# A change to a kernel

A Trainium2 kernel in Tile. Each change is traced through the code before it is run; then its result is given, and at the end why.

## The inputs

From the reference program:

~~~python
D_MODEL = 1024
BATCH = 1
SEQ = 1024
DEPTH = 1
N_META = 16
BLOCK = 128
MLA_HEADS = 8
QK_NOPE = 64
QK_ROPE = 32
V_HEAD = 64
Q_LORA = 256
KV_LORA = 128
ROPE_THETA = 10000.0
MLA_WIDTH = MLA_HEADS * V_HEAD
CONV_CH = 512
CONV_K = 31
CONV_WIDTH = CONV_CH
MIX_WIDTH = MLA_WIDTH + CONV_WIDTH
IN_COLS = 2 * CONV_CH + Q_LORA + KV_LORA + QK_ROPE
N_KEYS = 128
N_EXPERTS = N_KEYS * N_KEYS
PEER_HEADS = 8
PEER_DK = 128
PEER_DK_HALF = PEER_DK // 2
PEER_TOPK = 16
PEER_CHUNK = 128
NORM_EPS = 1e-6
kernel_name = "hymba_conformer_mla_peer_block"
_drawn_inputs = setup_inputs
def setup_inputs(seed: int = 0) -> dict:
    key = jax.random.key(seed)
    ks = jax.random.split(key, 24)
    f32 = jnp.float32
    L, D = DEPTH, D_MODEL
    def nrm(k, shape, scale):
        return jax.random.normal(k, shape, f32) * scale
    def gain(k, shape):
        return 1.0 + 0.02 * jax.random.normal(k, shape, f32)
    return {
        "x": jax.random.normal(ks[0], (BATCH, SEQ, D), f32),
        "meta": nrm(ks[1], (N_META, D), 1.0),
        "g_mix_norm": gain(ks[2], (L, D)),
        "w_in": nrm(ks[3], (L, D, IN_COLS), D ** -0.5),
        "g_q": gain(ks[4], (L, Q_LORA)),
        "w_uq": nrm(ks[5], (L, Q_LORA, MLA_HEADS * (QK_NOPE + QK_ROPE)), Q_LORA ** -0.5),
        "g_kv": gain(ks[6], (L, KV_LORA)),
        "w_ukv": nrm(ks[7], (L, KV_LORA, MLA_HEADS * (QK_NOPE + V_HEAD)), KV_LORA ** -0.5),
        "conv_w": nrm(ks[8], (L, CONV_K, CONV_CH), CONV_K ** -0.5),
        "conv_b": nrm(ks[9], (L, CONV_CH), 0.02),
        "g_conv_ln": gain(ks[10], (L, CONV_CH)),
        "b_conv_ln": nrm(ks[11], (L, CONV_CH), 0.02),
        "g_out_attn": gain(ks[12], (L, MLA_WIDTH)),
        "g_out_conv": gain(ks[13], (L, CONV_WIDTH)),
        "w_out": nrm(ks[14], (L, MIX_WIDTH, D), MIX_WIDTH ** -0.5),
        "g_ffn_norm": gain(ks[15], (L, D)),
        "peer_wq": nrm(ks[16], (L, D, PEER_HEADS * PEER_DK), D ** -0.5),
        "peer_keys": nrm(ks[17], (L, PEER_HEADS, 2, N_KEYS, PEER_DK_HALF), PEER_DK_HALF ** -0.5),
        "peer_u": nrm(ks[18], (L, N_EXPERTS, D), D ** -0.5),
        "peer_v": nrm(ks[19], (L, N_EXPERTS, D), (PEER_HEADS * PEER_TOPK) ** -0.5),
        "g_final": gain(ks[20], (D,)),
    }
def setup_inputs(seed=0):
    import zlib
    import numpy as np
    out = dict(_drawn_inputs(seed))
    spreads = {}
    factors = {'g_mix_norm': 2.895,
     'g_q': 5.579,
     'g_kv': 3.195,
     'conv_b': 2.904,
     'g_conv_ln': 13.796,
     'b_conv_ln': 14.235,
     'g_out_attn': 18.566,
     'g_out_conv': 18.527,
     'g_ffn_norm': 32.546,
     'g_final': 8.832}
    for name, (base, spread) in spreads.items():
        noise = np.random.default_rng([zlib.crc32(name.encode()), seed]).standard_normal(out[name].shape)
        drawn = base * np.exp(spread * noise) if base else spread * noise
        out[name] = __import__('jax').numpy.asarray(drawn.astype(out[name].dtype))
    for name, factor in factors.items():
        out[name] = (out[name] * factor).astype(out[name].dtype)
    return out
~~~

## The kernel

This version passes the check below. Parts that the changes do not touch are left out, as marked.

~~~python
import itertools
import math
from contextlib import ExitStack
from types import SimpleNamespace
import numpy as np
import concourse.bass as bass
import concourse.tile as tile
from concourse import mybir
from concourse._compat import with_exitstack
from concourse.masks import make_identity
F32 = mybir.dt.float32
F32R = mybir.dt.float32r
BF = mybir.dt.bfloat16
F16 = mybir.dt.float16
I32 = mybir.dt.int32
U32 = mybir.dt.uint32
AF = mybir.ActivationFunctionType
OP = mybir.AluOpType
AX = mybir.AxisListType
PSUM = bass.MemoryType.PSUM
DRAM = bass.MemoryType.DRAM
P = 128
D = 1024
KD = D // P
S = 1024
NM = 16
T = S + NM
NC = S // P
CH = 512
CK = 31
QL = 256
H = 8
DQ = 96
DN = 64
DR = 32
HF = DR // 2
DV = 64
LAT = 416
NK = 128
TK = 16
EPS = 1e-6
BIG = 3.0e38
BLOCKS = [(0, 1, 0, 8), (1, 1, 0, 4), (2, 2, 0, 2), (4, 4, 0, 1),
          (0, 1, 8, 8), (1, 1, 4, 4), (2, 1, 2, 3), (3, 1, 2, 2), (4, 1, 1, 2), (5, 3, 1, 1), (8, 8, 0, 1)]
NCAND = sum(na * nb for _, na, _, nb in BLOCKS)
NC1 = sum(na * nb for _, na, _, nb in BLOCKS[:4])
HB = 1
SC = [(0, 128), (128, 128), (256, 256), (512, 256), (768, 256)]
WMAX = max(n for _, n in SC)
NW = WMAX // P
TC = 260
SETS = [[-1, 0, 1], [2, 3, 4], [5, 6, 7]]
WT = 512
ORDER = "B1 C1 S1 B2 C2 T1 S2 B3 C3 T2 S3 B4 X0 C4 T3 E0 E1 Y0 S4 T4 E2 N0 E3 U3 G32 D0"
RATE = 1.1
CONV_POOL = [3]
GATHER = [0, 1, 2, 3]
DENSE = [4, 5, 6, 7]
ND = len(DENSE) * P
WRAW = 8
WRAW0 = 5
WS = 4
CSPLIT = 640
NG = 4
NPR = 5
TG = 32
TH = 8
GSCALE = 2.0 ** 14
STB = 3
ALP = [1, 3]
GEB = 3
UB = (4, 3)
XB = "c"
HACC = 1
RP = ['f', 'a', 'o']
PGT = "bs"
RSQRT_MAGIC = float(0x5F3759DF - 2 ** 22 - 2 ** 30)
@with_exitstack
def trunk_kernel(ctx, tc, x, meta, g_mix, w_ab, w_lat, g_q, w_uq, g_kv, w_ukv, conv_w, conv_b,
                 g_ln, b_ln, g_out, w_out, g_ffn, wq, keys, u_tab, v_tab, u_t, g_fin, cs, out):
    nc = tc.nc
    V, A, G, PE = nc.vector, nc.scalar, nc.gpsimd, nc.tensor
    RW = dict(reuse_waits="tile")
    const = ctx.enter_context(tc.tile_pool(name="const", bufs=1))
    dram = ctx.enter_context(tc.tile_pool(name="dram", bufs=1, space=DRAM))
    banks = {}
    def bank(name, shape=(P, 512), tag="c"):
        pool, n, t = banks[tag]
        return pool.tile(list(shape), F32, name=name, tag=t, bufs=n)
    def open_banks(pool, **tags):
        banks.update({t: (pool, n, t) for t, n in tags.items()})
    def bank_b(name, shape=(P, 512)):
        return bank(name, shape, "b")
    h_d = [dram.tile([P, D], F32, name=f"h_d{c}") for c in range(NC)]
    xn_d = [dram.tile([P, D], F32, name=f"xn_d{c}") for c in range(NC)]
    g_d = dram.tile([NK // NG, P, ND // TG, NG * TG], F32, name="g_d")
    q_d = [dram.tile([DQ, H, P], F32, name=f"q_d{c}") for c in range(NC)]
    k_d = [dram.tile([DQ, H, P], F32, name=f"k_d{c}") for c in range(NC)]
    v_d = [dram.tile([P, H, DV], F32, name=f"v_d{c}") for c in range(NC)]
    y_d = [dram.tile([P, CH], F32, name=f"y_d{c}") for c in range(NC)]
    km_d = dram.tile([DQ, H, NM], F32, name="km_d")
    vm_d = dram.tile([NM, H, DV], F32, name="vm_d")
    ident = const.tile([P, P], F32, name="ident")
    make_identity(nc, ident)
    ident_b = const.tile([P, P], BF, name="ident_b")
    V.tensor_copy(ident_b, ident)
    mask_b = const.tile([P, P], BF, name="mask_b")
    G.memset(mask_b, 0.0)
    G.affine_select(out=mask_b, in_=mask_b, pattern=[[-1, P]], compare_op=OP.is_ge, fill=-1e30,
                    base=0, channel_multiplier=1)
    iota_c = const.tile([P, NCAND, 8], F16, name="iota_c")
    G.iota(iota_c, pattern=[[1, NCAND], [0, 8]], base=0, channel_multiplier=0, allow_small_or_imprecise_dtypes=True)
    def load(pool, ap, shape, name):
        t = pool.tile(shape, F32, name=name)
        nc.sync.dma_start(t, ap)
        return t
    def load_bcast(t, ap):
        nc.sync.dma_start(t, bass.AP(tensor=ap.tensor, offset=ap.offset, ap=[[0, P], [1, t.shape[-1]]]))
        return t
    def rsqrt(ss, n, width, name):
        p = ss.shape[0]
        t = const.tile([P, 3, width], F32, name=name, tag=f"rs{width}", bufs=6)
        m, y, w = t[:p, 0], t[:p, 1], t[:p, 2]
        V.tensor_scalar(m, ss, -0.5 / n, -0.5 * EPS, op0=OP.mult, op1=OP.add)
        V.tensor_scalar(y.bitcast(I32), m.bitcast(I32), -0.5, RSQRT_MAGIC, op0=OP.mult, op1=OP.add)
        for _ in range(3):
            if width == 1:
                V.tensor_scalar(w, y, y, m, op0=OP.mult, op1=OP.mult)
            else:
                V.tensor_tensor(w, y, y, op=OP.mult)
                V.tensor_tensor(w, w, m, op=OP.mult)
            V.scalar_tensor_tensor(y, w, 1.5, y, op0=OP.add, op1=OP.mult)
        return y
    pow_c = const.tile([P, 2, 2], F32, name="pow_c")
    G.memset(pow_c[:, 0], EPS)
    G.memset(pow_c[:, 1], -0.5)
    def rsqrt_p(ms, name):
        p, w = ms.shape
        G.tensor_tensor(ms, ms, pow_c[:p, 0, :w], op=OP.add)
        G.tensor_tensor(ms, ms, pow_c[:p, 1, :w], op=OP.pow)
        return ms
    def sumsq(src, name, p=P, scale=1.0, pool=const):
        n = src.shape[-1]
        junk = pool.tile([P, D], BF, name=name + "j", tag="junk", bufs=1)
        ss = const.tile([P, 1], F32, name=name, tag="ss", bufs=8)
        A.activation(junk[:p, :n], src, AF.Square, accum_out=ss[:p], scale=scale)
        return ss[:p]
    def inv_rms(src, name):
        n = src.shape[-1]
        if name[0] in RP:
            return rsqrt_p(sumsq(src, name[0] + "s" + name[1:], P, n ** -0.5), name)
        return rsqrt(sumsq(src, name[0] + "s" + name[1:]), n, 1, name[0] + "r" + name[1:])
    def transpose_to(dst, src, m):
        PE.transpose(dst, src, ident[:m, :m])
    def split_w(pool, ap, shape, name, bufs, eng):
        nk, n = shape
        raw = pool.tile([P, WT], F32, name=name + "r", tag="wraw", bufs=4)
        hi = pool.tile([P, WT], F32R, name=name + "h", tag="whi", bufs=bufs)
        lo = pool.tile([P, WT], F32R, name=name + "l", tag="wlo", bufs=bufs)
        r, hh, ll = [t[:, :nk * n].rearrange("p (k n) -> p k n", n=n) for t in (raw, hi, lo)]
        nc.sync.dma_start(r, ap)
        A.activation(hh, r, AF.Copy)
        eng.tensor_tensor(ll, r, hh.bitcast(F32), op=OP.subtract)
        return hh, ll
    def load_w(pool, ap, shape, name):
        t = pool.tile([P, WT], F32, name=name, tag="wraw", bufs=dim.wraw)
        r = t.rearrange("p (k n) -> p k n", n=shape[1])[:, :shape[0]]
        nc.sync.dma_start(r, ap)
        return r
    def mm3(dst, lhs, rhs, first, last):
        for j, (l, r) in enumerate(((lhs[0], rhs[0]), (lhs[0], rhs[1]), (lhs[1], rhs[0]))):
            PE.matmul(dst, l, r, start=first and j == 0, stop=last and j == 2)
    def to_T(src, m, XT, c0, k0=0, nk=KD, bank=bank):
        for b in range(0, nk, 4):
            n = min(4, nk - b)
            tp = bank("tp")
            for j in range(n):
                transpose_to(tp[:, j * P:j * P + m], src[:m, (b + j) * P:(b + j + 1) * P], m)
            tv = tp.rearrange("p (k t) -> p k t", t=P)[:, :n, :m]
            if not isinstance(XT, (list, tuple)):
                A.activation(XT[:, k0 + b:k0 + b + n, c0:c0 + m], tv, AF.Copy)
                continue
            A.activation(XT[0][:, k0 + b:k0 + b + n, c0:c0 + m], tv, AF.Copy)
            V.tensor_tensor(XT[1][:, k0 + b:k0 + b + n, c0:c0 + m], tv,
                            XT[0][:, k0 + b:k0 + b + n, c0:c0 + m].bitcast(F32), op=OP.subtract)
    def col0(j):
        return 0 if j < 0 else NM + j * P
    def rows(j):
        return NM if j < 0 else P
    def phase_a():
        ax_ctx, aw_ctx = ExitStack(), ExitStack()
        ps_a = ExitStack()
        psa = ps_a.enter_context(tc.tile_pool(name="psa", bufs=1, space=PSUM, **RW))
        open_banks(psa, ac=2, ab=2, ap=3, aq=1)
        al = al_ctx.enter_context(tc.tile_pool(name="al", bufs=1, **RW))
        pj = al_ctx.enter_context(tc.tile_pool(name="pj", bufs=1, **RW))
        ax = ax_ctx.enter_context(tc.tile_pool(name="ax", bufs=1, **RW))
        aw = aw_ctx.enter_context(tc.tile_pool(name="aw", bufs=1, **RW))
        def r4(name):
            return al.tile([P, D], F32, name=name, tag="late", bufs=2)
        XT = [ax.tile([P, KD, T], F32R, name=f"hn{i}") for i in range(2)]
        gmix = load_bcast(aw.tile([P, D], F32, name="gmix"), g_mix)
        lats = {}
        def norm_in(j):
            m = rows(j)
            xt = r4(f"x{j}")
            nc.sync.dma_start(xt[:m], meta if j < 0 else x[j * P:(j + 1) * P])
            r = rsqrt_p(sumsq(xt[:m], f"xs{j}", m, D ** -0.5, al), f"xr{j}")
            V.scalar_tensor_tensor(xt[:m], xt[:m], r, gmix[:m], op0=OP.mult, op1=OP.mult)
            to_T(xt, m, XT, col0(j), bank=lambda n: bank(n, tag="ab"))
        def latent(si, js):
            pl = [bank(f"lat{j}", tag="ap") for j in js]
            for k in range(KD):
                w = split_w(aw, w_lat[:, k:k + 1], (1, LAT), f"wl{si}_{k}", WS, G)
                for i, j in enumerate(js):
                    c0, m = col0(j), rows(j)
                    mm3(pl[i][:m, :LAT], (XT[0][:, k, c0:c0 + m], XT[1][:, k, c0:c0 + m]),
                        (w[0][:, 0], w[1][:, 0]), k == 0, k == KD - 1)
            for i, j in enumerate(js):
                lats[j] = pj.tile([P, LAT], F32, name=f"l{j}", tag="lat", bufs=NC + 1)
                A.activation(lats[j][:rows(j)], pl[i][:rows(j), :LAT], AF.Copy)
        def project(j):
            m = rows(j)
            l = lats[j]
            ss = pj.tile([P, 2], F32, name=f"ls{j}", tag="ls", bufs=2)
            junk = al.tile([P, D], BF, name=f"lj{j}", tag="junk", bufs=1)
            A.activation(junk[:m, :QL], l[:m, :QL], AF.Square, accum_out=ss[:m, 0:1], scale=QL ** -0.5)
            A.activation(junk[:m, :P], l[:m, QL:QL + P], AF.Square, accum_out=ss[:m, 1:2], scale=P ** -0.5)
            r = rsqrt_p(ss[:m], f"lq{j}")
            V.tensor_scalar(l[:m, :QL], l[:m, :QL], r[:, 0:1], None, op0=OP.mult)
            V.tensor_scalar(l[:m, QL:QL + P], l[:m, QL:QL + P], r[:, 1:2], None, op0=OP.mult)
            tp = bank(f"lt{j}", tag="aq")
            for b in range(3):
                transpose_to(tp[:, b * P:b * P + m], l[:m, b * P:(b + 1) * P], m)
            lT = pj.tile([P, 3, P], F32, name=f"lT{j}", tag="lT", bufs=2)
            A.activation(lT[:, :, :m], tp.rearrange("p (k t) -> p k t", t=P)[:, :3, :m], AF.Copy)
            cst = pj.tile([P, DR], F32, name=f"cst{j}", tag="cst", bufs=2)
            nc.sync.dma_start(cst[:m], cs[col0(j):col0(j) + m])
            def rope(dst, src, nh):
                co = cst[:m, None, :HF].broadcast_to([m, nh, HF])
                sn = cst[:m, None, HF:].broadcast_to([m, nh, HF])
                t = pj.tile([P, 4, H, HF], F32, name="rt", tag="rt", bufs=1)
                x1, x2 = src[:, :, :HF], src[:, :, HF:]
                tt = [t[:m, q, :nh] for q in range(4)]
                V.tensor_tensor(tt[0], x1, co, op=OP.mult)
                V.tensor_tensor(tt[1], x2, sn, op=OP.mult)
                V.tensor_tensor(tt[2], x2, co, op=OP.mult)
                V.tensor_tensor(tt[3], x1, sn, op=OP.mult)
                V.tensor_tensor(dst[:, :, :HF], tt[0], tt[1], op=OP.subtract)
                V.tensor_tensor(dst[:, :, HF:], tt[2], tt[3], op=OP.add)
            def headsT(src, dst_d, name):
                ht = pj.tile([DQ, H, P], F32, name=name, tag="hT", bufs=2)
                for b in range(2):
                    tq = bank("tq", tag="ap")
                    for q in range(4):
                        transpose_to(tq[:DQ, q * P:q * P + m], src[:m, 4 * b + q], m)
                    A.activation(ht[:, 4 * b:4 * b + 4, :m], tq.rearrange("p (k t) -> p k t", t=P)[:DQ, :, :m], AF.Copy)
                nc.scalar.dma_start(dst_d, ht[:, :, :m])
            kf = pj.tile([P, H, DQ], F32, name=f"kf{j}", tag="qk", bufs=2)
            vt = pj.tile([P, H, DV], F32, name=f"vt{j}", tag="vt", bufs=1)
# ... lines 261 to 266 left out
            kr = pj.tile([P, 1, DR], F32, name=f"kr{j}", tag="kr", bufs=1)
# ... lines 268 to 271 left out
            if j >= 0:
                qf = pj.tile([P, H, DQ], F32, name=f"qf{j}", tag="qk", bufs=2)
# ... lines 274 to 280 left out
        def conv_v(b, c0, n, acc):
            for k in range(CK):
                hv = hist[b][:, NM + c0 + k:NM + c0 + k + n]
                if k == 0:
                    V.tensor_scalar(acc, hv, cw[:, b, 0:1], cb[:, b:b + 1], op0=OP.mult, op1=OP.add)
                else:
                    V.scalar_tensor_tensor(acc, hv, cw[:, b, k:k + 1], acc, op0=OP.mult, op1=OP.add)
        def conv_g(b, c0, n, acc, pool):
            acc2 = pool.tile([P, n], F32, name=f"odd{b}_{c0}", tag=f"odd{n}", bufs=1)
            for k in range(CK):
# ... lines 291 to 296 left out
                else:
                    tmp = pool.tile([P, n], F32, name=f"ct{b}_{k}", tag=f"ct{n}", bufs=2 if c0 else 4)
# ... lines 299 to 301 left out
        def conv_ln(j, accs):
# ... lines 303 to 305 left out
            st = al.tile([P, 8], F32, name=f"st{j}", tag="st", bufs=2)
# ... lines 307 to 327 left out
        A.activation(wukv, wukv, AF.Copy, scale=gkv[:, 0:1])
# ... lines 329 to 335 left out
        gln = load_bcast(al.tile([P, CH], F32, name="gln"), g_ln)
        bln = load_bcast(al.tile([P, CH], F32, name="bln"), b_ln)
        goc = load_bcast(al.tile([P, CH], F32, name="goc"), g_out[CH:])
        hist = [al.tile([P, 30 + T], F32, name=f"hist{b}") for b in range(4)]
# ... lines 340 to 342 left out
        for b in range(4):
            ws = [[split_w(aw, w_ab[4 * half + b, :, kk:kk + 4], (4, P), f"w{b}_{half}_{kk}", WS, G) for kk in (0, 4)]
                  for half in range(2)]
            for q in range(0, T, TC):
# ... lines 347 to 354 left out
                sg = aw.tile([P, TC], F32, name=f"sg{b}_{q}", tag="sg", bufs=2)
                A.activation(sg, pp[1][:, :TC], AF.Sigmoid)
                V.tensor_tensor(hist[b][:, 30 + q:30 + q + TC], pp[0][:, :TC], sg, op=OP.mult)
            a0 = al.tile([P, P], F32, name=f"first{b}")
# ... lines 359 to 366 left out
        late = al_ctx.enter_context(tc.tile_pool(name="late", bufs=1, **RW))
# ... lines 368 to 371 left out
        for b in range(4):
            a = (late if b in CONV_POOL else al).tile([P, S - P], F32, name=f"acc{b}")
# ... lines 374 to 382 left out
    def attend_first():
        qt = bp.tile([DQ, H, P], F32, name="qt0")
        nc.sync.dma_start(qt, q_d[0])
        kh = bp.tile([DQ, H, P], F32, name="kh0")
        nc.sync.dma_start(kh, k_d[0])
        vh = bp.tile([P, H, DV], F32, name="vh0")
        nc.sync.dma_start(vh, v_d[0])
        sm = bp.tile([P, H, NM], F32, name="sm0")
        t = bp.tile([P, 5, H], F32, name="ast0")
        oa = bp.tile([P, H, DV], F32, name="oa0")
# ... lines 393 to 397 left out
        for h0 in range(0, H, 4):
# ... lines 399 to 403 left out
            pr = bp.tile([P, 4, P], F32, name=f"pr0_{h0}", tag="pr", bufs=2)
            A.activation(pr, s, AF.Copy)
            m = bp.tile([P, 4], F32, name=f"mx0_{h0}", tag="mx", bufs=2)
# ... lines 407 to 417 left out
            pT = bp.tile([P, 4, P], F32, name=f"pT0_{h0}", tag="pT", bufs=2)
# ... lines 419 to 424 left out
    def attend(si):
        s0, n = SC[si]
        nt, t0 = n // P, s0 // P
        pms, st, oa, qT = [], [], [], []
        for j in range(nt):
            qt = bp.tile([DQ, H, P], F32, name=f"qT{si}_{j}", tag="qT", bufs=dim.nw)
# ... lines 431 to 435 left out
            sm = bp.tile([P, H, NM], F32, name=f"sm{si}_{j}", tag="sm", bufs=dim.nw)
            A.activation(sm, bm[:, :P].rearrange("p (h k) -> p h k", k=NM), AF.Copy)
            t = bp.tile([P, 5, H], F32, name=f"ast{si}_{j}", tag="ast", bufs=dim.nw)
            V.tensor_reduce(t[:, 0], sm, axis=AX.X, op=OP.max)
            pms.append(sm)
            st.append(t)
            oa.append(bp.tile([P, H, DV], F32, name=f"oa{si}_{j}", tag="oa", bufs=dim.nw))
        for h in range(H):
            kh = bp.tile([DQ, dim.nk, P], F32, name=f"kh{si}_{h}", tag="kh", bufs=2)
            if h % 2 == 0:
                vh2 = bp.tile([P, dim.nk, 2, DV], F32, name=f"vh{si}_{h}", tag="vh", bufs=2)
            for c in range(t0 + nt):
                nc.sync.dma_start(kh[:, c], k_d[c][:, h])
                if h % 2 == 0:
                    nc.sync.dma_start(vh2[:, c], v_d[c][:, h:h + 2])
            vh = vh2[:, :, h % 2]
            for j in range(nt):
                nb = t0 + j + 1
                pieces = [(b, min(nb, b + 4)) for b in range(0, nb, 4)]
                t = st[j]
                mx = bp.tile([P, 4], F32, name=f"mx{si}_{h}_{j}", tag="mx", bufs=4)
                sp = []
                for i, (b, e) in enumerate(pieces):
                    s = bank(f"sp{si}_{h}_{j}_{i}", tag="s")
                    PE.matmul(s[:, :(e - b) * P], qT[j][:, h], kh[:, b:e].rearrange("p c t -> p (c t)"),
                              start=True, stop=e < nb)
                    if e == nb:
                        PE.matmul(s[:, (nb - 1 - b) * P:(nb - b) * P], ident_b, mask_b, start=False, stop=True)
                    w = (e - b) * P
                    pr = bp.tile([P, min(4, dim.nk) * P], F32, name=f"pr{si}_{h}_{j}_{i}", tag="pr", bufs=NPR)
                    A.activation(pr[:, :w], s[:, :w], AF.Copy)
                    V.tensor_reduce(mx[:, i:i + 1], pr[:, :w], axis=AX.X, op=OP.max)
                    sp.append(pr)
# ... lines 469 to 474 left out
                for i, (b, e) in enumerate(pieces):
# ... lines 476 to 481 left out
                    pT = bp.tile([P, min(4, dim.nk), P], F32, name=f"pT{si}_{h}_{j}_{i}", tag="pT", bufs=3)
                    tv = tp[:, :w].rearrange("p (c t) -> p c t", t=P)
                    A.activation(pT[:, :e - b], tv, AF.Copy)
                    pTs.append(pT)
                po = bank_b(f"po{si}_{h}_{j}")
                for q in range(nb):
                    PE.matmul(po[:, :DV], pTs[q // 4][:, q % 4], vh[:, q], start=q == 0, stop=q == nb - 1)
                A.activation(oa[j][:, h], po[:, :DV], AF.Copy)
        return attend_out(si, pms, st, oa)
    def attend_out(si, pms, st, oa):
        s0, n = SC[si]
        nt, t0 = n // P, s0 // P
        MT = cp.tile([P, KD, dim.nw * P], F32, name=f"mt{si}", tag="mt", bufs=2)
        for j in range(nt):
            y = bp.tile([P, CH], F32, name=f"yl{si}_{j}", tag="yl", bufs=1)
            nc.sync.dma_start(y, y_d[t0 + j])
            to_T(y, P, MT, j * P, 4, 4, bank=bank_b)
            tp = bank_b("pmt")
            transpose_to(tp[:, :P], pms[j].rearrange("p h k -> p (h k)"), P)
            pmT = bp.tile([P, P], F32, name=f"pmT{si}_{j}", tag="pmT", bufs=1)
            A.activation(pmT, tp[:, :P], AF.Copy)
            pm = bank_b("pmo")
            PE.matmul(pm, pmT, v_m.rearrange("p h d -> p (h d)"), start=True, stop=True)
            t = st[j]
            V.tensor_tensor(t[:, 4], t[:, 1], t[:, 3], op=OP.add)
            if t0 + j >= 4:
                V.tensor_tensor(t[:, 4], t[:, 4], t[:, 2], op=OP.add)
            V.reciprocal(t[:, 4], t[:, 4])
            V.tensor_tensor(oa[j], oa[j], pm.rearrange("p (h d) -> p h d", d=DV), op=OP.add)
            V.tensor_tensor(oa[j], oa[j], t[:, 4, :, None].broadcast_to([P, H, DV]), op=OP.mult)
            of = oa[j].rearrange("p h d -> p (h d)")
            ra = inv_rms(of, f"a{si}_{j}")
            V.scalar_tensor_tensor(of, of, ra, goa, op0=OP.mult, op1=OP.mult)
            to_T(of, P, MT, j * P, 0, 4, bank=bank_b)
        return MT
    def mix_out(si, MT):
        s0, n = SC[si]
        nt, t0 = n // P, s0 // P
        hs = [cp.tile([P, D], F32, name=f"hs{si}_{j}", tag="hs", bufs=dim.nw) for j in range(nt)]
        for j in range(nt):
            nc.sync.dma_start(hs[j], x[(t0 + j) * P:(t0 + j + 1) * P])
        for nn in range(4):
            w = [load_w(cp, w_out[nn, :, 2 * kk:2 * kk + 2], (2, 256), f"wo{si}_{nn}_{kk}") for kk in range(4)]
            for j in range(nt):
                pb = bank(f"op{si}_{nn}_{j}")[:, :256]
                for k in range(KD):
                    PE.matmul(pb, MT[:, k, j * P:(j + 1) * P], w[k // 2][:, k % 2], start=k == 0, stop=k == KD - 1)
                hv = hs[j][:, nn * 256:(nn + 1) * 256]
                V.tensor_tensor(hv, hv, pb, op=OP.add)
        NT = cp.tile([P, KD, dim.nw * P], F32, name=f"nt{si}", tag="mt", bufs=2)
        for j in range(nt):
            c = t0 + j
            nc.scalar.dma_start(h_d[c], hs[j])
            r = inv_rms(hs[j], f"f{si}_{j}")
            V.scalar_tensor_tensor(hs[j], hs[j], r, gffn, op0=OP.mult, op1=OP.mult)
            nc.scalar.dma_start(xn_d[c], hs[j])
            to_T(hs[j], P, NT, j * P)
        sv = [sel.tile([P, H, 2, TK], F32, name=f"sv{si}_{j}", tag="sv", bufs=dim.nw) for j in range(nt)]
        sx = [sel.tile([P, H, 2, TK], U32, name=f"sx{si}_{j}", tag="sx", bufs=dim.nw) for j in range(nt)]
        for h in range(H):
            pb = bank(f"q{si}_{h}")
            for kk in range(0, KD, 4):
                w = load_w(cp, wq[h, :, kk:kk + 4], (4, P), f"wq{si}_{h}_{kk}")
                for k in range(4):
                    PE.matmul(pb[:, :n], w[:, k], NT[:, kk + k, :n], start=kk + k == 0, stop=kk + k == KD - 1)
            kbd = cp.tile([P, 2 * NK], F32, name=f"kbd{si}_{h}", tag="kbd", bufs=2)
            nc.sync.dma_start(kbd, keys[h])
            qp = cp.tile([P, dim.nw * P], F32, name=f"qp{si}_{h}", tag="qp", bufs=2)
            A.activation(qp[:, :n], pb[:, :n], AF.Copy)
            for j in range(nt):
                sb = bank(f"s{si}_{h}_{j}")
                PE.matmul(sb[:, :2 * NK], qp[:, j * P:(j + 1) * P], kbd, start=True, stop=True)
                s = cp.tile([P, 2, NK], F32, name=f"s_{si}_{h}_{j}", tag="s", bufs=2)
                A.activation(s, sb[:, :2 * NK].rearrange("p (a b) -> p a b", b=NK), AF.Copy)
                for p in range(2):
                    top16(sv[j][:, h, p], sx[j][:, h, p], s[:, p], NK)
        tops[si] = [(t0 + j, sv[j], sx[j]) for j in range(nt)]
    def top16(v, i, s, w):
        V.max(out=v[:, 0:8], in_=s)
        V.max_index(i[:, 0:8], v[:, 0:8], s)
        V.match_replace(out=s, in_to_replace=v[:, 0:8], in_values=s, imm_value=-BIG)
        V.max(out=v[:, 8:16], in_=s)
        V.max_index(i[:, 8:16], v[:, 8:16], s)
    chunks = [None] * NC
    MTs, tops, weights, picks = {}, {}, {}, {}
    def select(c, sv, sx):
        si = sel.tile([P, H, 2, TK], F32, name=f"si{c}", tag="sif", bufs=1)
        V.tensor_copy(si, sx)
        cand = sel.tile([P, H, NCAND], F32, name=f"cand{c}", tag="cand", bufs=1)
        cidx = sel.tile([P, H, NCAND], F32, name=f"cidx{c}", tag="cidx", bufs=1)
        V.tensor_scalar(si[:, :, 0], si[:, :, 0], float(NK), None, op0=OP.mult)
        o = 0
        for a0, na, b0, nb in BLOCKS:
            sh = [P, H, na, nb]
            for eng, dst, src in ((V, cand, sv), (G, cidx, si)):
                eng.tensor_tensor(dst[:, :, o:o + na * nb].rearrange("p h (a b) -> p h a b", b=nb),
                                  src[:, :, 0, a0:a0 + na, None].broadcast_to(sh),
                                  src[:, :, 1, None, b0:b0 + nb].broadcast_to(sh), op=OP.add)
            o += na * nb
        tv = sel.tile([P, H, TK], F32, name=f"tv{c}", tag="tv", bufs=1)
        ti = sel.tile([P, H, TK], U32, name=f"ti{c}", tag="ti", bufs=1)
        for h in range(H):
            top16(tv[:, h], ti[:, h], cand[:, h], NCAND)
        tf = sel.tile([P, H, TK], F16, name=f"tf{c}", tag="tf", bufs=1)
        V.tensor_copy(tf, ti)
        e = sel.tile([P, H, TK], F32, name=f"ef{c}", tag="ef", bufs=dim.nw)
        for h in range(0, H, HB):
            for i, n in enumerate((NC1, NCAND)):
                ks = slice(8 * i, 8 * i + 8)
                sh = [P, HB, n, 8]
                eq = sel.tile(sh, F16, name=f"eq{c}_{h}_{i}", tag=f"eq{i}", bufs=2)
                pr = sel.tile(sh, F32, name=f"ep{c}_{h}_{i}", tag=f"ep{i}", bufs=2)
                V.tensor_tensor(eq, tf[:, h:h + HB, None, ks].broadcast_to(sh), iota_c[:, None, :n].broadcast_to(sh), op=OP.is_equal)
                G.tensor_tensor(pr, eq, cidx[:, h:h + HB, :n, None].broadcast_to(sh), op=OP.mult)
                V.tensor_reduce(e[:, h:h + HB, ks], pr.rearrange("p h c k -> p h k c"), axis=AX.X, op=OP.add)
        g = sel.tile([P, H, TK], F32, name=f"gg{c}", tag="gg", bufs=dim.nw)
        gs = sel.tile([P, H], F32, name=f"gs{c}", tag="gs", bufs=1)
        V.tensor_tensor(g, tv, tv[:, :, 0:1].broadcast_to([P, H, TK]), op=OP.subtract)
        A.activation(g, g, AF.Exp)
        V.tensor_reduce(gs, g, axis=AX.X, op=OP.add)
        V.reciprocal(gs, gs)
        ef = e.rearrange("p h k -> p (h k)")
        if c in GATHER:
            gk = const.tile([P, H, TK], F32, name=f"gk{c}", tag="gk", bufs=len(GATHER))
            V.tensor_tensor(gk, g, gs[:, :, None].broadcast_to([P, H, TK]), op=OP.mult)
            ei = const.tile([P, P], I32, name=f"ei{c}", tag="ei", bufs=len(GATHER))
            V.tensor_copy(ei, ef)
            chunks[c] = (gk, ei)
        else:
            V.tensor_tensor(g, g, gs[:, :, None].broadcast_to([P, H, TK]), op=OP.mult)
        picks[c] = (ef, g)
    def turn(c):
        ef, g = picks[c]
        tp = bank(f"et{c}", (P, 4, P), "s" if c in DENSE else "c")
        transpose_to(tp[:, 0], ef, P)
        eT = const.tile([P, P], I32, name=f"eT{c}", tag="eT", bufs=5)
        V.tensor_copy(eT, tp[:, 0])
        if c in GATHER:
            chunks[c] += (eT,)
        else:
            transpose_to(tp[:, 1], g.rearrange("p h k -> p (h k)"), P)
            t = sel.tile([P, 4, P], F16, name=f"gd{c}", tag="gd", bufs=len(DENSE))
            A.activation(t[:, 0], tp[:, 1], AF.Copy, scale=GSCALE)
            V.scalar_tensor_tensor(t[:, 1], tp[:, 1], GSCALE, t[:, 0], op0=OP.mult, op1=OP.subtract)
            ii = sel.tile([P, 2, P], I32, name=f"ii{c}", tag="ii", bufs=1)
            V.tensor_scalar(ii[:, 0], eT, 7, None, op0=OP.logical_shift_right)
            V.tensor_scalar(ii[:, 1], eT, NK - 1, None, op0=OP.bitwise_and)
            V.tensor_copy(t[:, 2:4], ii)
            chunks[c] = t
    def gather_u(c):
        g, ei = chunks[c][:2]
        xn = gu.tile([P, D], F32, name=f"xn{c}", tag="xn", bufs=1)
        nc.sync.dma_start(xn, xn_d[c])
        dots = gu.tile([P, P], F32, name=f"dots{c}", tag="dots", bufs=2)
        weights[c] = dots
        for j in range(P):
            if j and j % 4 == 0:
                yield
            ug = gu.tile([P, D], F32, name=f"ug{c}_{j}", tag="ug", bufs=3)
            G.indirect_dma_start(out=ug, out_offset=None, in_=u_tab,
                                 in_offset=bass.IndirectOffsetOnAxis(ap=ei[:, j:j + 1], axis=0))
            junk = gu.tile([P, D], BF, name="ujunk", tag="ujunk", bufs=1)
# ... lines 644 to 647 left out
    def gather_v(c):
        g, ei, eT = chunks[c]
        tp = psv.tile([P, 4, P], F32, name=f"wt{c}", tag="gv", bufs=1)
        transpose_to(tp[:, 0], weights[c], P)
        wT = gp.tile([P, 4, 4, 8], F32, name=f"wT{c}", tag="wT", bufs=2)
        V.tensor_copy(wT.rearrange("p a b c -> p (a b c)"), tp[:, 0])
        acc = psv.tile([P, D], F32, name=f"gv{c}", tag="gv", bufs=1)
        for q in range(4):
            w = wd[q % 2]
            for old in ([q - 2] if q > 1 else [q + 2] if c != GATHER[0] else []):
                V.memset(w[:, :, 8 * old::33][:, :, :8], 0.0)
            V.tensor_copy(w[:, :, 8 * q::33][:, :, :8], wT[:, :, q])
            for i in range(8):
                vg = []
                for j in range(4):
                    t = 32 * j + 8 * q + i
                    vg.append(gp.tile([P, D], F32, name=f"vg{c}_{t}", tag="vg", bufs=7))
                    G.indirect_dma_start(out=vg[j], out_offset=None, in_=v_tab,
                                         in_offset=bass.IndirectOffsetOnAxis(ap=eT[:, t:t + 1], axis=0))
                for n in range(2):
# ... lines 668 to 672 left out
        ht = gp.tile([P, D], F32, name=f"ht{c}", tag="vg", bufs=7)
# ... lines 674 to 676 left out
    def gather_all():
        streams = [gather_u(GATHER[0])]
        for k in range(len(GATHER) + 1):
            for _ in itertools.zip_longest(*streams):
                yield
            streams = [gather_v(c) for c in GATHER[k:k + 1]] + [gather_u(c) for c in GATHER[k + 1:k + 2]]
    def finish(c, ht):
        r = inv_rms(ht, f"o{c}")
        V.scalar_tensor_tensor(ht, ht, r, gfin, op0=OP.mult, op1=OP.mult)
        nc.scalar.dma_start(out[c * P:(c + 1) * P], ht)
    def expand(ci):
        c = DENSE[ci]
        t = chunks[c]
        for q in range(P // TG):
            st = [ex.tile([P, NK // 2, TG], F32, name=f"st{c}_{q}_{i}", tag="st", bufs=STB) for i in range(2)]
            for r0 in range(0, TG, TH):
                def col(r):
                    return t[:, r, None, q * TG + r0:q * TG + r0 + TH].broadcast_to([P, NK, TH])
                one, two, ah, al = [ex.tile([P, NK, TH], F16, name=f"{n}{c}_{q}_{r0}", tag=n, bufs=b)
# ... lines 696 to 712 left out
    def dense_x():
        for ci, c in enumerate(DENSE):
            for hf in range(2):
                r = du.tile([P, 512], F32, name=f"xd{c}_{hf}", tag="ge", bufs=GEB)
                nc.sync.dma_start(r, xn_d[c][:, hf * 512:(hf + 1) * 512])
                to_T(r, P, XD, ci * P, 4 * hf, 4, bank=lambda n: bank(n, (P, 512), XB))
    def split(pool, ap, name, n, k, kr):
        raw = pool.tile([P, 512], F32, name=name + "r", tag=n + "r", bufs=kr)
        hi = pool.tile([P, 512], F32R, name=name + "h", tag=n + "h", bufs=k)
        lo = pool.tile([P, 512], F32R, name=name + "l", tag=n + "l", bufs=k)
        nc.sync.dma_start(raw, ap)
        A.activation(hi, raw, AF.Copy)
        V.tensor_tensor(lo, raw, hi.bitcast(F32), op=OP.subtract)
        return hi, lo
    def dense_u(i1, bank):
        pa = bank(f"pa{i1}")
        for hf in range(2):
            u = split(du, u_t[i1, :, 4 * hf:4 * hf + 4], f"u{i1}_{hf}", "u", UB[1], UB[0])
            for k in range(4):
                kd = 4 * hf + k
                mm3(pa, (u[0][:, k * P:(k + 1) * P], u[1][:, k * P:(k + 1) * P]),
                    (XD[0][:, kd], XD[1][:, kd]), kd == 0, kd == KD - 1)
        ge = du.tile([P, ND], F32, name=f"ge{i1}", tag="ge", bufs=GEB)
        A.activation(ge, pa, AF.Gelu)
        return ge
    def dense():
        dn = ctx.enter_context(tc.tile_pool(name="dn", bufs=1, **RW))
        psd = ctx.enter_context(tc.tile_pool(name="psd", bufs=1, space=PSUM, **RW))
        def pbank(name):
            return psd.tile([P, 512], F32, name=name, tag="act", bufs=2 + 1)
        acc = dn.tile([P, len(DENSE), D], F32, name="acc")
        if HACC:
            for ci, c in enumerate(DENSE):
                nc.sync.dma_start(acc[:, ci], h_d[c])
        done = 0
        for g in range(NK // NG):
            gt = dn.tile([P, ND // TG, NG, TG], F32, name=f"gt{g}", tag="gt", bufs=1)
            nc.sync.dma_start(gt.rearrange("p a b c -> p a (b c)"), g_d[g])
            W = []
            for b in range(NG):
                i1 = NG * g + b
                ge = ges.pop(0) if ges else dense_u(i1, pbank)
                gev = ge.rearrange("p (a t) -> p a t", t=TG)
                V.tensor_tensor(gev, gev, gt[:, :, b], op=OP.mult)
                wh = dn.tile([P, ND], F32R, name=f"wh{i1}", tag="wh", bufs=5)
                wl = dn.tile([P, ND], F32R, name=f"wl{i1}", tag="wl", bufs=4)
                A.activation(wh, ge, AF.Copy)
                V.tensor_tensor(wl, ge, wh.bitcast(F32), op=OP.subtract)
                W.append((wh, wl))
                while done < RATE * (i1 + 1):
                    next(steps, None)
                    done += 1
            for hf in range(2):
                vs = [split(dn, v_tab[(NG * g + b) * P:(NG * g + b + 1) * P, hf * 512:(hf + 1) * 512],
                            f"v{g}_{b}_{hf}", "v", 5, 4) for b in range(NG)]
                for ci in range(len(DENSE)):
                    pv = psd.tile([P, 512], F32, name=f"pv{g}_{hf}_{ci}", tag="pv", bufs=3)
                    for b in range(NG):
                        mm3(pv, (W[b][0][:, ci * P:(ci + 1) * P], W[b][1][:, ci * P:(ci + 1) * P]), vs[b], b == 0, b == NG - 1)
                    a = acc[:, ci, hf * 512:(hf + 1) * 512]
                    if g == 0 and not HACC:
                        V.tensor_copy(a, pv)
                    else:
                        V.tensor_tensor(a, a, pv, op=OP.add)
        for _ in steps:
            pass
        for ci, c in enumerate(DENSE):
            if HACC:
                finish(c, acc[:, ci])
                continue
            ht = gp.tile([P, D], F32, name=f"ht{c}", tag="vg", bufs=7)
            nc.sync.dma_start(ht, h_d[c])
            V.tensor_tensor(ht, ht, acc[:, ci], op=OP.add)
            finish(c, ht)
    dim = SimpleNamespace(nw=1, nk=1, wraw=WRAW0)
    al_ctx, cp_ctx, bp_ctx, ex_ctx, sel_ctx, ps_ctx = [ctx.enter_context(ExitStack()) for _ in range(6)]
    def attend_pool(side):
        pool = bp_ctx.enter_context(tc.tile_pool(name="bp", bufs=1, side=side, **RW))
        km = pool.tile([DQ, H, NM], F32, name="k_m")
        nc.sync.dma_start(km, km_d)
        vm = pool.tile([P, H, DV], F32, name="v_m")
        V.memset(vm, 0.0)
        for h in range(H):
            nc.sync.dma_start(vm[h * NM:(h + 1) * NM, h], vm_d[:, h])
        return pool, km, vm, load_bcast(pool.tile([P, CH], F32, name="goa"), g_out[:CH])
    def mix_pool(side):
        pool = cp_ctx.enter_context(tc.tile_pool(name="cp", bufs=1, side=side, **RW))
        return pool, load_bcast(pool.tile([P, D], F32, name="gffn"), g_ffn)
    def select_pool():
        return sel_ctx.enter_context(tc.tile_pool(name="sel", bufs=1, side="right", **RW))
    front = phase_a()
    next(front)
    gu = ctx.enter_context(tc.tile_pool(name="gu", bufs=1, side="right", **RW))
    ps = ps_ctx.enter_context(tc.tile_pool(name="ps0", bufs=1, space=PSUM, **RW))
    open_banks(ps, c=2, b=2, s=1, ap=2, aq=1)
    banks["ab"] = banks["b"]
    sel = select_pool()
    cp, gffn = mix_pool("right")
    bp, k_m, v_m, goa = attend_pool("left")
    MTs[0] = attend_first()
    mix_out(0, MTs[0])
    for t in tops[0]:
        select(*t)
        turn(t[0])
    for _ in front:
        pass
    for c_ in (bp_ctx, cp_ctx, sel_ctx, ps_ctx, al_ctx):
        c_.close()
    dim = SimpleNamespace(nw=NW, nk=NC, wraw=WRAW)
    psv = ctx.enter_context(tc.tile_pool(name="psv", bufs=1, space=PSUM, **RW))
    ps = ps_ctx.enter_context(tc.tile_pool(name="ps", bufs=1, space=PSUM, **RW))
    open_banks(ps, c=2, b=2, s=2)
    gp = ctx.enter_context(tc.tile_pool(name="gp", bufs=1, side="right", **RW))
    sel = select_pool()
    cp, gffn = mix_pool("left")
    bp, k_m, v_m, goa = attend_pool("right")
    gfin = load_bcast(gp.tile([P, D], F32, name="gfin"), g_fin)
    wd = [gp.tile([P, 4, 8 * 32], F32, name=f"wd{q}") for q in range(2)]
# ... lines 831 to 833 left out
    for step in ORDER.split():
        i = int(step[1:])
        if step[0] == "B":
            MTs[i] = attend(i)
        elif step[0] == "C":
            mix_out(i, MTs[i])
        elif step[0] == "S":
            for t in tops[i]:
                select(*t)
        elif step[0] == "T":
            for t in tops[i]:
                turn(t[0])
        elif step[0] == "X":
            bp_ctx.close()
            ex = ex_ctx.enter_context(tc.tile_pool(name="ex", bufs=1, side="right", **RW))
            io = ex.tile([P, NK, TH], F16, name="io")
            G.iota(io, pattern=[[1, NK], [0, TH]], base=0, channel_multiplier=0, allow_small_or_imprecise_dtypes=True)
        elif step[0] == "Y":
            cp_ctx.close()
            dx = ctx.enter_context(tc.tile_pool(name="dx", bufs=1, **RW))
            XD = (dx.tile([P, KD, ND], F32R, name="xdh"), dx.tile([P, KD, ND], F32R, name="xdl"))
            du = ctx.enter_context(tc.tile_pool(name="du", bufs=1, **RW))
            ges = []
        elif step[0] == "N":
            dense_x()
        elif step[0] == "U":
            ges += [dense_u(k, lambda n: bank(n, (P, 512), XB)) for k in range(i)]
        elif step[0] == "E":
            expand(i)
        elif step[0] == "D":
            ex_ctx.close()
            sel_ctx.close()
            ps_ctx.close()
            dense()
        else:
            for _ in range(i):
                next(steps)
def _layout(i):
    f = {k: np.ascontiguousarray(np.asarray(v)) for k, v in i.items()}
    c = np.ascontiguousarray
    def blocks(w, n):
        d, m = w.shape
        return c(w.reshape(d // P, P, m // n, n).transpose(2, 1, 0, 3))
    def cols(g):
        return c(g.reshape(-1, P).T)
    w_in = f["w_in"][0]
    keys = f["peer_keys"][0]
    kbd = np.zeros((2, 64, H, 2, NK), np.float32)
    for p in range(2):
        kbd[p, :, :, p, :] = keys[:, p].transpose(2, 0, 1)
    freq = np.float32(10000.0) ** (-np.arange(HF, dtype=np.float32) / np.float32(HF))
    ang = np.arange(T, dtype=np.float32)[:, None] * freq[None, :].astype(np.float32)
    cs = np.concatenate([np.cos(ang), np.sin(ang)], axis=1).astype(np.float32)
    return [
        f["x"][0], f["meta"], f["g_mix_norm"][0],
        blocks(w_in[:, :2 * CH], P), blocks(w_in[:, 2 * CH:], LAT)[0],
# ... lines 890 to 894 left out
        blocks(f["w_out"][0], 256), f["g_ffn_norm"][0], blocks(f["peer_wq"][0], P),
        c(kbd.reshape(P, H, 2 * NK).transpose(1, 0, 2)), f["peer_u"][0], f["peer_v"][0],
        c(f["peer_u"][0].reshape(NK, P, KD, P).transpose(0, 3, 2, 1)), f["g_final"], cs,
    ]
def kernel(**inputs):
# ... lines 900 to 905 left out
    for n, a in enumerate(_layout(inputs)):
        name = f"in_{n}_dram"
        arrays[name] = np.ascontiguousarray(a)
        args.append(nc.dram_tensor(name, a.shape, _mybir.dt.from_np(a.dtype), kind="ExternalInput").ap())
    args.append(nc.dram_tensor("out_0_dram", (S, D), _mybir.dt.float32, kind="ExternalOutput").ap())
    with _tile.TileContext(nc, schedule_with_timeline_sim=True) as tc:
        trunk_kernel(tc, *args)
    r = _run(nc, [arrays], core_ids=[0])
    return np.asarray(r.results[0]["out_0_dram"]).reshape(1, S, D)
~~~

## The check

Each version is built for the chip and then run in the instruction-level simulator with its race detector on. The run must end, and the outputs must be finite and agree with the reference within bounds. A version can fail by a data race, a semaphore race, a deadlock, NaN or inf, wrong values, a read of memory that it has not written, or a refusal by the build. The simulator fills memory that was never written with NaN and refuses most reads of bytes that still belong to an earlier tile. Tile gives a tile its slot at its first write; tiles of one tag take their slots in the order in which the code first writes them, while other ready work may be reordered; a deadlock over slots is found when the kernel is built.

## Change 1, to the kernel above

~~~diff
--- before.py
+++ after.py
@@ -51,7 +51,9 @@
 TC = 260
 SETS = [[-1, 0, 1], [2, 3, 4], [5, 6, 7]]
 WT = 512
-ORDER = "B1 C1 S1 B2 C2 T1 S2 B3 C3 T2 S3 B4 X0 C4 T3 E0 E1 Y0 S4 T4 E2 N0 E3 U3 G32 D0"
+LATE = [2]
+LTAG = "c"
+ORDER = "B1 C1 S1 B2 C2 T1 B3 C3 L2 S3 L3 B4 X0 C4 T3 E0 E1 Y0 S4 T4 E2 N0 E3 U3 G32 D0"
 RATE = 1.1
 CONV_POOL = [3]
 GATHER = [0, 1, 2, 3]
@@ -97,6 +99,7 @@
     q_d = [dram.tile([DQ, H, P], F32, name=f"q_d{c}") for c in range(NC)]
     k_d = [dram.tile([DQ, H, P], F32, name=f"k_d{c}") for c in range(NC)]
     v_d = [dram.tile([P, H, DV], F32, name=f"v_d{c}") for c in range(NC)]
+    qk_d = [dram.tile([P, H, P], F32, name=f"qk_d{c}") for c in range(NC)]
     y_d = [dram.tile([P, CH], F32, name=f"y_d{c}") for c in range(NC)]
     km_d = dram.tile([DQ, H, NM], F32, name="km_d")
     vm_d = dram.tile([NM, H, DV], F32, name="vm_d")
@@ -536,26 +539,45 @@
             V.scalar_tensor_tensor(hs[j], hs[j], r, gffn, op0=OP.mult, op1=OP.mult)
             nc.scalar.dma_start(xn_d[c], hs[j])
             to_T(hs[j], P, NT, j * P)
-        sv = [sel.tile([P, H, 2, TK], F32, name=f"sv{si}_{j}", tag="sv", bufs=dim.nw) for j in range(nt)]
-        sx = [sel.tile([P, H, 2, TK], U32, name=f"sx{si}_{j}", tag="sx", bufs=dim.nw) for j in range(nt)]
+        late = si in LATE
+        if not late:
+            top = [pick_tiles(t0 + j) for j in range(nt)]
         for h in range(H):
             pb = bank(f"q{si}_{h}")
             for kk in range(0, KD, 4):
                 w = load_w(cp, wq[h, :, kk:kk + 4], (4, P), f"wq{si}_{h}_{kk}")
                 for k in range(4):
                     PE.matmul(pb[:, :n], w[:, k], NT[:, kk + k, :n], start=kk + k == 0, stop=kk + k == KD - 1)
+            qp = cp.tile([P, dim.nw * P], F32, name=f"qp{si}_{h}", tag="qp", bufs=2)
+            A.activation(qp[:, :n], pb[:, :n], AF.Copy)
+            if late:
+                for j in range(nt):
+                    nc.scalar.dma_start(qk_d[t0 + j][:, h], qp[:, j * P:(j + 1) * P])
+                continue
             kbd = cp.tile([P, 2 * NK], F32, name=f"kbd{si}_{h}", tag="kbd", bufs=2)
             nc.sync.dma_start(kbd, keys[h])
-            qp = cp.tile([P, dim.nw * P], F32, name=f"qp{si}_{h}", tag="qp", bufs=2)
-            A.activation(qp[:, :n], pb[:, :n], AF.Copy)
             for j in range(nt):
-                sb = bank(f"s{si}_{h}_{j}")
-                PE.matmul(sb[:, :2 * NK], qp[:, j * P:(j + 1) * P], kbd, start=True, stop=True)
-                s = cp.tile([P, 2, NK], F32, name=f"s_{si}_{h}_{j}", tag="s", bufs=2)
-                A.activation(s, sb[:, :2 * NK].rearrange("p (a b) -> p a b", b=NK), AF.Copy)
-                for p in range(2):
-                    top16(sv[j][:, h, p], sx[j][:, h, p], s[:, p], NK)
-        tops[si] = [(t0 + j, sv[j], sx[j]) for j in range(nt)]
+                match(cp, t0 + j, h, qp[:, j * P:(j + 1) * P], kbd, *top[j], bank)
+        tops[si] = [(t0 + j, *top[j]) for j in range(nt)] if not late else None
+    def pick_tiles(c):
+        return (sel.tile([P, H, 2, TK], F32, name=f"sv{c}", tag="sv", bufs=dim.nw),
+                sel.tile([P, H, 2, TK], U32, name=f"sx{c}", tag="sx", bufs=dim.nw))
+    def match(pool, c, h, q, kbd, sv, sx, bank):
+        sb = bank(f"s{c}_{h}")
+        PE.matmul(sb[:, :2 * NK], q, kbd, start=True, stop=True)
+        s = pool.tile([P, 2, NK], F32, name=f"s_{c}_{h}", tag="s", bufs=2)
+        A.activation(s, sb[:, :2 * NK].rearrange("p (a b) -> p a b", b=NK), AF.Copy)
+        for p in range(2):
+            top16(sv[:, h, p], sx[:, h, p], s[:, p], NK)
+    def match_late(c):
+        top = pick_tiles(c)
+        for h in range(H):
+            q = sel.tile([P, P], F32, name=f"ql{c}_{h}", tag="ql", bufs=2)
+            nc.sync.dma_start(q, qk_d[c][:, h])
+            kbd = sel.tile([P, 2 * NK], F32, name=f"kl{c}_{h}", tag="kl", bufs=2)
+            nc.sync.dma_start(kbd, keys[h])
+            match(sel, c, h, q, kbd, *top, lambda n: bank(n, tag=LTAG))
+        return [(c, *top)]
     def top16(v, i, s, w):
         V.max(out=v[:, 0:8], in_=s)
         V.max_index(i[:, 0:8], v[:, 0:8], s)
@@ -840,6 +862,10 @@
         elif step[0] == "S":
             for t in tops[i]:
                 select(*t)
+        elif step[0] == "L":
+            for t in match_late(i):
+                select(*t)
+            turn(i)
         elif step[0] == "T":
             for t in tops[i]:
                 turn(t[0])
~~~

### Trace

1. The hunks, in order.
- Constants: `LATE = [2]` and `LTAG = "c"` are added. `ORDER` loses `S2` and `T2`, and gains `L2` after `C3` and `L3` after `S3`.
- DRAM: `qk_d`, eight tiles of [128, 8, 128] F32.
- `mix_out`: for a late `si` it skips the score work and stores each head's `qp` to `qk_d` on the scalar queue. Otherwise it calls `pick_tiles` and `match`. The `qp` copy moves ahead of the `kbd` load.
- New `pick_tiles` (tags `sv`, `sx`, `bufs=dim.nw`), `match` (tag `s` in a given pool, one PSUM tile), `match_late` (tags `ql`, `kl`, `s` in `sel`, PSUM tag `c`).
- The step loop: `L` runs `match_late(i)`, `select`, `turn(i)`.

2. Which chunks does each step name? `SC[2] = (256, 256)` covers chunks 2 and 3, and `SC[3] = (512, 256)` covers 4 and 5. `LATE` holds `si` values, while `match_late(c)` takes a chunk. `L2` and `L3` therefore name exactly the two chunks that `mix_out(2)` deferred. `tops[2]` becomes None, and no `S2` or `T2` is left to iterate over it. GATHER chunks 2 and 3 receive `chunks[c]` in `select` and the `eT` in `turn`, before `G32` runs. The indices agree.

3. Is `qk_d` written before it is read, in matching shape? In `C2`, t0 = 2 and nt = 2. For h = 0 the loop stores `qp[:, 0:128]` to `qk_d[2][:, 0]` and `qp[:, 128:256]` to `qk_d[3][:, 0]`; h = 3 and h = 7 do the same at their own head. Each target `[:, h]` is [128, 128], and `q` in `match_late` is [P, P]. `n` is 256, so `A.activation(qp[:, :n], ...)` has filled both halves. All eight heads are written in `C2`, before `L2` in the code, and these are Tile DRAM tiles, so the store-to-load dependency is tracked. The Trainium skill's DMA page says a dependent DMA needs the first one's full completion semaphore; Tile emits that wait. No fault here.

4. Are the operands of `match` legal? The matmul output is `sb[:, :256]`, 1 KiB of a 2 KiB bank, with lhsT [128, 128] and rhs [128, 256], both F32 in SBUF. `start=True, stop=True` makes a group of one. The activation moves PSUM to SBUF on ScalarE. PSUM tag `c` in pool `ps` has 2 buffers, and each `sb` is released after that copy, so the eight heads rotate. In `mix_out`, moving the `kbd` load behind `qp` changes no data: `kbd` is still loaded before its `match`.

5. Are the helper bindings live? `pick_tiles` and `match` are defined in the same function body before any step calls `mix_out`. `sel` and `dim` are read at call time; in the first use `nw=1` and only `sv0` is made, in the later pools `nw=NW=WMAX // P=2`. `match_late` passes a lambda over the outer `bank`, while the parameter `bank` inside `match` shadows it only locally. This closes.

6. How do the `sv` and `sx` slots run through the new order? Each tag has 2 slots in the second `sel` pool. First writes come from `top16` through `V.max(out=v[:, 0:8], ...)` and `V.max_index`. The code order of first writes is:
- `C1`: `sv1`, slot A. `S1` runs `select(1)` and releases it.
- `C2`: late, so no tile.
- `C3`: `si=3` is not late, so `match` writes `sv4` (slot B) and `sv5` (slot A).
- `L2`: `match_late(2)` makes `sv2`, the fourth tile, which needs a slot that `sv4` or `sv5` holds.
- `S3`: `select(4)` and `select(5)`, the readers of `sv4` and `sv5`.
So `sv2` and `sx2` can be written only after `select(4)` or `select(5)` has read its pair, and those calls stand after `L2` in the code. The naming in the old version kept this apart: `S2` stood before `C3`, so chunks 2 and 3 were released before 4 and 5 were written.

7. Could the scheduler pull `select(4)` ahead of `L2`, since ready work may be reordered? The first instruction of `select(4)` is `V.tensor_copy(si, sx)`, whose output `si` has `tag="sif", bufs=1`. First writes of one tag keep code order, and `select(2)` in `L2` writes its `sif` tile earlier in the code. That earlier write reads `sx2`. The chain is:
- `sx2`'s first write waits for the release of `sx4` (or `sx5`).
- That release waits for `select(4)`'s (or `select(5)`'s) `tensor_copy` into `sif`.
- That `sif` write waits behind `select(2)`'s `sif` write.
- `select(2)`'s `sif` write reads `sx2`.
The chain is a cycle. `cand` (`bufs=1`), written from `sv`, closes the same ring for `sv2`: `cand` of chunk 4 follows `cand` of chunk 2, which needs `sv2`. No permitted order breaks it, because the only readers of `sx4` and `sx5` are in `select`.

8. Does a second ring exist at `L3`, supposing step 7's ring were absent? Tags `ef` and `gg` have `bufs=dim.nw`, that is 2. `select` writes them for chunks 2, 4, 5, 3 in that order. `turn(2)` inside `L2` frees chunk 2's `ef`, then 4 and 5 fill both slots. Chunk 3's `ef` needs chunk 4's to be released, and `ef` of chunk 4 is last read by `turn(4)` in `T3`. `turn(4)` writes an `eT` tile, a tag where chunk 3's `eT` comes first in the code, and that one reads chunk 3's `ef`. This is a cycle too, of the same kind.

9. Do the other new tags close? `ql`, `kl` and `s` in `sel` have 2 slots each, and every tile is consumed within its own head's `match`, so they rotate. They add 1024 + 2048 + 2048 = 5120 bytes per partition to `sel`. Parts of `bp` are left out, so the right-hand total cannot be formed, and growth is small.

10. Weighing. The DRAM hand-off and the operands hold. The slot rings of steps 6 to 8 are certain on every schedule and are met when slots are handed out, before any instruction executes; the earlier one is at `sv2`/`sx2` in `L2`. A space refusal is only a remote possibility. The forecast is that the build finds a deadlock over the slots of tags `sv` and `sx`.

Verdict before the run: it deadlocks (chance of passing: 3 in 100).

### Result

The version deadlocked.

~~~text
DeadlockException: Deadlock detected!
Tile wo4_2_0_8557 (needed by I-8558, InstDMACopy from kernel.py::171) is waiting for a slot of tag 'wraw' of pool 'cp' (bufs=8); all of that tag's slots are held by wo4_0_0_8501, wo4_0_1_8503, wo4_0_2_8505, wo4_0_3_8507, wo4_1_0_8529, wo4_1_1_8531, wo4_1_2_8533, wo4_1_3_8535.
Tile kbd4_2_8763 (needed by I-8764, InstDMACopy from kernel.py::558) is waiting for a slot of tag 'kbd' of pool 'cp' (bufs=2); all of that tag's slots are held by kbd4_0_8673, kbd4_1_8718.
Tile s_2_2_6750 (needed by I-6751, InstActivation from kernel.py::569) is waiting for a slot of tag 's' of pool 'sel' (bufs=2); all of that tag's slots are held by s_2_0_6714, s_2_1_6732.
Tile sv2_6706 (needed by I-6716, InstMax from kernel.py::582) is waiting for a slot of tag 'sv' of pool 'sel' (bufs=2); all of that tag's slots are held by sv4_6342, sv5_6344.
Tile s2_4_6784 (needed by I-6785, InstMatmult from kernel.py::567) is waiting for a slot of tag 'c' of pool 'ps' (bufs=2); all of that tag's slots are held by s2_2_6748, s2_3_6766.
Tile ql2_6_6816 (needed by I-6817, InstDMACopy from kernel.py::576) is waiting for a slot of tag 'ql' of pool 'sel' (bufs=2); all of that tag's slots are held by ql2_4_6780, ql2_5_6798.
Tile kl2_6_6818 (needed by I-6819, InstDMACopy from kernel.py::578) is waiting for a slot of tag 'kl' of pool 'sel' (bufs=2); all of that tag's slots are held by kl2_4_6782, kl2_5_6800.
Tile xn3_20259 (needed by I-20260, InstDMACopy from kernel.py::656) is waiting for a slot of tag 'xn' of pool 'gu' (bufs=1); all of that tag's slots are held by xn2_16285.
If the tiles on a line above must be live at the same time, raise bufs= for their tag or give some of them another tag.
  line 937, in kernel: with _tile.TileContext(nc, schedule_with_timeline_sim=True) as tc:
~~~

## Why change 1 failed

Another version passed the same check. Against the failing version (the hunks that bear on the fault; 3 others are left out):

~~~diff
--- before.py
+++ after.py
@@ -51,15 +51,13 @@
 TC = 260
 SETS = [[-1, 0, 1], [2, 3, 4], [5, 6, 7]]
 WT = 512
-LATE = [2]
-LTAG = "c"
-ORDER = "B1 C1 S1 B2 C2 T1 B3 C3 L2 S3 L3 B4 X0 C4 T3 E0 E1 Y0 S4 T4 E2 N0 E3 U3 G32 D0"
+ORDER = "B1 C1 S1 B2 C2 T1 S2 B3 C3 T2 S3 B4 X0 C4 T3 E0 E1 Y0 S4 T4 E2 N0 E3 U3 G32 D0"
 RATE = 1.1
 CONV_POOL = [3]
 GATHER = [0, 1, 2, 3]
 DENSE = [4, 5, 6, 7]
 ND = len(DENSE) * P
-WRAW = 8
+WRAW = 4
 WRAW0 = 5
 WS = 4
 CSPLIT = 640
@@ -539,45 +536,28 @@
             V.scalar_tensor_tensor(hs[j], hs[j], r, gffn, op0=OP.mult, op1=OP.mult)
             nc.scalar.dma_start(xn_d[c], hs[j])
             to_T(hs[j], P, NT, j * P)
-        late = si in LATE
-        if not late:
-            top = [pick_tiles(t0 + j) for j in range(nt)]
+        sv = [sel.tile([P, H, 2, TK], F32, name=f"sv{si}_{j}", tag="sv", bufs=dim.nw) for j in range(nt)]
+        sx = [sel.tile([P, H, 2, TK], U32, name=f"sx{si}_{j}", tag="sx", bufs=dim.nw) for j in range(nt)]
         for h in range(H):
             pb = bank(f"q{si}_{h}")
             for kk in range(0, KD, 4):
                 w = load_w(cp, wq[h, :, kk:kk + 4], (4, P), f"wq{si}_{h}_{kk}")
                 for k in range(4):
                     PE.matmul(pb[:, :n], w[:, k], NT[:, kk + k, :n], start=kk + k == 0, stop=kk + k == KD - 1)
+            if si < 2:
+                kbds[h] = cp.tile([P, 2 * NK], F32, name=f"kbd{si}_{h}", tag="kbd", bufs=H if si else 2)
+                nc.sync.dma_start(kbds[h], keys[h])
+            kbd = kbds[h]
             qp = cp.tile([P, dim.nw * P], F32, name=f"qp{si}_{h}", tag="qp", bufs=2)
             A.activation(qp[:, :n], pb[:, :n], AF.Copy)
-            if late:
-                for j in range(nt):
-                    nc.scalar.dma_start(qk_d[t0 + j][:, h], qp[:, j * P:(j + 1) * P])
-                continue
-            kbd = cp.tile([P, 2 * NK], F32, name=f"kbd{si}_{h}", tag="kbd", bufs=2)
-            nc.sync.dma_start(kbd, keys[h])
             for j in range(nt):
-                match(cp, t0 + j, h, qp[:, j * P:(j + 1) * P], kbd, *top[j], bank)
-        tops[si] = [(t0 + j, *top[j]) for j in range(nt)] if not late else None
-    def pick_tiles(c):
-        return (sel.tile([P, H, 2, TK], F32, name=f"sv{c}", tag="sv", bufs=dim.nw),
-                sel.tile([P, H, 2, TK], U32, name=f"sx{c}", tag="sx", bufs=dim.nw))
-    def match(pool, c, h, q, kbd, sv, sx, bank):
-        sb = bank(f"s{c}_{h}")
-        PE.matmul(sb[:, :2 * NK], q, kbd, start=True, stop=True)
-        s = pool.tile([P, 2, NK], F32, name=f"s_{c}_{h}", tag="s", bufs=2)
-        A.activation(s, sb[:, :2 * NK].rearrange("p (a b) -> p a b", b=NK), AF.Copy)
-        for p in range(2):
-            top16(sv[:, h, p], sx[:, h, p], s[:, p], NK)
-    def match_late(c):
-        top = pick_tiles(c)
-        for h in range(H):
-            q = sel.tile([P, P], F32, name=f"ql{c}_{h}", tag="ql", bufs=2)
-            nc.sync.dma_start(q, qk_d[c][:, h])
-            kbd = sel.tile([P, 2 * NK], F32, name=f"kl{c}_{h}", tag="kl", bufs=2)
-            nc.sync.dma_start(kbd, keys[h])
-            match(sel, c, h, q, kbd, *top, lambda n: bank(n, tag=LTAG))
-        return [(c, *top)]
+                sb = bank(f"s{si}_{h}_{j}")
+                PE.matmul(sb[:, :2 * NK], qp[:, j * P:(j + 1) * P], kbd, start=True, stop=True)
+                s = cp.tile([P, 2, NK], F32, name=f"s_{si}_{h}_{j}", tag="s", bufs=2)
+                A.activation(s, sb[:, :2 * NK].rearrange("p (a b) -> p a b", b=NK), AF.Copy)
+                for p in range(2):
+                    top16(sv[j][:, h, p], sx[j][:, h, p], s[:, p], NK)
+        tops[si] = [(t0 + j, sv[j], sx[j]) for j in range(nt)]
     def top16(v, i, s, w):
         V.max(out=v[:, 0:8], in_=s)
         V.max_index(i[:, 0:8], v[:, 0:8], s)
@@ -862,10 +842,6 @@
         elif step[0] == "S":
             for t in tops[i]:
                 select(*t)
-        elif step[0] == "L":
-            for t in match_late(i):
-                select(*t)
-            turn(i)
         elif step[0] == "T":
             for t in tops[i]:
                 turn(t[0])
~~~

The message's deciding line is `sv2` waiting in `sel`, with both slots held by `sv4` and `sv5`. `ORDER` runs `C3` before `L2`. In `C3`, `match` first-writes `sv4` and `sv5`; with `bufs=dim.nw`, which is 2 here, both slots of tag `sv` are taken. Their last reader, `select`, runs for chunks 4 and 5 in `S3`, after `L2`.

`L2` then needs a slot for `sv2`. It frees only once `select(4)` or `select(5)` has read its pair, but these write `sif` and `cand` tiles (`bufs=1`) behind the `select(2)` ones, which read `sx2` and `sv2`. The rule is the code-order first write of one tag; the ring follows from the code.

The other lines are likely consequences: `s` of `sel` is held until `top16` can write `sv2`, so the `c` bank stays held, `ql` and `kl` queue behind it, the matmuls that read the held `wo4` and `kbd4` tiles lack a bank, and `xn3` waits for `xn2`, whose gather needs `ei` of chunk 2.

The repair restores `S2` before `C3` and drops `match_late` and the `L` step, so both chunk pairs are read before the next is written. That cures the ring. The original order protected these tags in the same way.

On a chip. The build stops while the instructions are being ordered, so no program exists and nothing reaches a chip.

The trace in hindsight. The forecast was right. Steps 6 and 7 decided it: the first writes run `sv1`, `sv4`, `sv5`, `sv2`, and the message prints the same holders.

Step 8 is false where it says "This is a cycle too". `ef` of chunk 4 is last read by `transpose_to(tp[:, 0], ef, P)`, which writes a PSUM tile of tag `s`, not the `eT` tile; `V.tensor_copy(eT, tp[:, 0])` reads only `tp`. So chunk 4's `ef` slot can free ahead of `eT` of chunk 3, and by the printed lines that ring does not close (not run). Step 10 repeats the error where it calls the rings of "steps 6 to 8" certain; that holds only for steps 6 and 7. The passing version has no `L` steps and turns chunks 2 and 3 in `T2` before `S3`.

The 5120 bytes of step 9 recount correctly. The result settles the `sv` doubt.

To carry over. When a change defers the reader of a tile past later producers of the same tag, list that tag's first writes in code order against `bufs`, and check that the readers which free the slots do not themselves queue behind the blocked tile through another tag, whose first writes keep code order too.
